# A change to a kernel

A Trainium2 kernel in raw Bass. Each change is traced through the code before it is run; then its result is given, and at the end why.

## The inputs

From the reference program:

~~~python
D_MODEL = 1024
BATCH = 1
SEQ = 512
DEPTH = 1
RWKV_HEAD = 64
D_RWKV = D_MODEL // 2
N_RWKV_HEADS = D_RWKV // RWKV_HEAD
DECAY_LORA = 64
AAA_LORA = 64
GATE_LORA = 160
LN_X_EPS = 64e-5
D_CONV = D_MODEL // 2
CONV_WIDTH = 3
N_MEM = 256
N_XHEADS = 4
XHEAD_DIM = D_MODEL // N_XHEADS
D_FF = 4 * D_MODEL
RMS_EPS = 1e-6
SPLITS = (D_RWKV, D_RWKV, D_RWKV, DECAY_LORA, AAA_LORA, GATE_LORA,
          D_CONV, D_CONV, D_CONV,
          D_MODEL, D_MODEL)
D_IN = sum(SPLITS)
RWKV_COLS = 3 * D_RWKV + DECAY_LORA + AAA_LORA + GATE_LORA
HEAD_DIM = 64
N_Q_HEADS = 8
N_KV_HEADS = 2
GQ = N_Q_HEADS // N_KV_HEADS
WINDOW = 128
BLOCK = 128
ROPE_THETA = 10000.0
D_A = N_Q_HEADS * HEAD_DIM
D_KV = N_KV_HEADS * HEAD_DIM
CHUNK = 128
N_GROUPS = 4
D_B = D_MODEL // 2
GROUP_W = D_B // N_GROUPS
EPS = 1e-6
NEG = -1e30
SPLIT_SIZES = [D_A, D_KV, D_KV, D_A,
               D_B, D_B, D_B,
               2 * D_MODEL]
SPLIT_IDX = [int(s) for s in np.cumsum(SPLIT_SIZES)[:-1]]
def setup_inputs(seed=0):
    out = dict(first_inputs(seed))
    for name, value in second_inputs(seed + 1).items():
        if name != "x":
            out[name + "_2"] = value
    return out
def setup_inputs(seed=0):
    import zlib
    import numpy as np
    out = dict(_drawn_inputs(seed))
    spreads = {}
    factors = {'b_gate': 8.0,
     'w_lora_w': 8.0,
     'a0': 5.54,
     'k_k': 4.368,
     'k_a': 3.78,
     'ln_x_w': 3.972,
     'ln_x_b': 8.0,
     'norm_xattn': 8.0,
     'norm_mem': 7.122,
     'g_post_2': 4.049,
     'sinks_2': 8.0,
     'ln_v_g_2': 7.999,
     'ln_v_b_2': 34.478,
     'b_s_2': 2.737,
     'norm_mlp': 3.776}
    for name, (base, spread) in spreads.items():
        noise = np.random.default_rng([zlib.crc32(name.encode()), seed]).standard_normal(out[name].shape)
        drawn = base * np.exp(spread * noise) if base else spread * noise
        out[name] = __import__('jax').numpy.asarray(drawn.astype(out[name].dtype))
    for name, factor in factors.items():
        out[name] = (out[name] * factor).astype(out[name].dtype)
    return out
~~~

## The kernel

This version passes the check below. Parts that the changes do not touch are left out, as marked.

~~~python
import concourse.bass as bass
from concourse import mybir
from concourse.alu_op_type import AluOpType as ALU
import numpy as np
F32, F32R, I32 = mybir.dt.float32, mybir.dt.float32r, mybir.dt.int32
ACT = mybir.ActivationFunctionType
AX = mybir.AxisListType
S = 512
D = 1024
NP = 128
KT = D // NP
N_MEM = 256
HEADS, HD = 8, 64
HALF = D // 2
FT = HALF // NP
L = 64
NC = S // L
# ... lines 18 to 23 left out
TB = S * 4
N_RW = 15
# ... lines 26 to 29 left out
VECS = [("norm_mix", 8), ("b_gate", 16), ("mu", 15), ("a0", 4), ("k_k", 4), ("k_a", 4), ("r_k", 4),
# ... lines 31 to 38 left out
N_VEC = _n
# ... lines 40 to 47 left out
N_MAT = _n
# ... lines 49 to 80 left out
W = 3
# ... lines 82 to 90 left out
RW = (12, 13, 14, 0, 4, 8, 1, 5, 9, 2, 6, 10, 3, 7, 11)
RW_ALONE, RW_LORA = 4, 8
# ... lines 93 to 99 left out
class Panels:
    def __init__(self, begin, step, end):
        self.begin, self.step, self.end, self.i, self.k = begin, step, end, 0, 0
    def steps(self, count):
        for _ in range(count):
            if self.k == 0:
                self.begin(self.i)
            self.step(self.i, self.k)
            self.k += 1
            if self.k == KT:
                self.leave()
    def multiply(self):
        self.begin(self.i)
        for k in range(KT):
            self.step(self.i, k)
# ... lines 115 to 120 stand in the diff
        for k in range(KT):
            self.step(self.i, k)
            self.step(self.i + 1, k)
        self.leave()
        self.leave()
# ... lines 126 to 129 left out
def build(nc, x_in, mem_in, panels, ada_w, vec_in, mat_in, win_in, lora_in, pos_in, sink_in, ws_in,
# ... lines 131 to 146 left out
    xT = place("xT", [NP, KT, S], r_x)
    opA = [place(f"opA_{p}", [NP, KT, S], r_opA + n * KT * TB, F32R) for n, p in enumerate(("hi", "lo"))]
    opB = [place(f"opB_{p}", [NP, KT, S], r_opB + n * KT * TB, F32R) for n, p in enumerate(("hi", "lo"))]
    WB = KT * NP * 4
    w_raw = [place(f"w_raw{j}", [NP, KT, NP], r_w + 2 * j * WB) for j in range(W)]
    w_lo = [place(f"w_lo{j}", [NP, KT, NP], r_w + 2 * j * WB, F32R) for j in range(W)]
    w_hi = [place(f"w_hi{j}", [NP, KT, NP], r_w + (2 * j + 1) * WB, F32R) for j in range(W)]
    P = place("P", [NP, N_IN2, S], r_p)
    rstd = place("rstd", [NP, S], r_rstd)
    pad = [place(f"pad{j}", [NP, S + 2], r_pad + j * (S + 8) * 4) for j in range(2)]
    tmp = [place(f"tmp{j}", [NP, S], r_tmp + j * TB) for j in range(2)]
    sq = [place(f"sq{j}", [NP, S], r_sq + j * TB) for j in range(2)]
    acc = place("acc", [NP, S], r_acc)
    acc2, r1 = place("acc2", [NP, S], r_pad), place("rstd_first", [NP, S], r_pad + TB)
    mats = place("mats", [NP, N_MAT], r_mat)
    vecs = place("vecs", [NP, N_VEC], r_vec)
# ... lines 163 to 165 left out
    lw = place("lora_w", [65, HALF], r_p + 15 * TB)
    la = place("lora_a", [NP, HALF], r_p + 16 * TB)
    lg = [place("lora_g0", [NP, HALF], r_p + 17 * TB), place("lora_g1", [32, HALF], r_p + 18 * TB)]
    th = place("tanh_wd", [65, S], r_p + 19 * TB)
    XSQ = GATE0 + 4
# ... lines 171 to 173 left out
    aa = place("a", [NP, FT, S], r_a)
    gg = place("g", [NP, FT, S], r_g)
    AR = place("AR", [NP, NC, 2 * L], r_x)
    BKt = place("BK_t", [NP, NC, NP], r_x + 4096)
    GT = place("GT", [NP, NC, 2, 2 * L], r_x + 8192)
    kk, t_b, kp, pinv = (place(f"work{n}", [NP, S], r_x + 8192 + n * TB) for n in range(4))
    BK = place("BK", [NP, NC, 2 * L], r_sg)
    At = place("A_t", [NP, NC, L], r_sg)
    UV = place("UV", [NP, NC, NP], r_sg + 4096)
    X = place("X", [NP, NC, L], r_p + 12 * TB)
# ... lines 184 to 188 left out
    y, ysq = place("y", [NP, S], r_p + 12 * TB), place("y_squared", [NP, S], r_p + 13 * TB)
    vs = place("v_copy", [NP, S], r_sq + TB)
    Pb = place("P_chunk", [NP, NC, L + 1], r_pb)
# ... lines 192 to 228 left out
    bank = [nc.alloc_psum_tensor(f"bank{b}", [NP, S], F32) for b in range(8)]
    def mat(name):
        a, w = MAT[name]
        return mats[:, a:a + w]
    def vec(name, m=0):
        c = m + COL[name]
        return vecs[:, c:c + 1]
    def c8(ap):
        return ap.rearrange("p (c l) -> p c l", c=NC)
    def wide(name, n):
        a, w = MAT[name]
        return mats[:, a:a + w].unsqueeze(1).broadcast_to([NP, n, w])
    def tiled(ap):
        return ap.rearrange("(k p) n -> p k n", p=NP)
# ... lines 243 to 258 stand in the diff
    mem_hi, mem_lo, mem_squared, mem_summed = (sem("mem_high"), sem("mem_low"), sem("mem_squared"), sem("mem_summed"))
    squared, summed, cleared = sem("tile_squared"), sem("squares_summed"), sem("sum_cleared")
    summed2 = sem("squares2_summed")
    mean_done, var_done, root_done, rstd_done = sem("mean_multiplied"), sem("variance"), sem("root"), sem("rstd")
    sum_v = sem("x_squares_on_vector")
    shifted, rw_done = sem("shift_difference"), sem("rw_tile")
    ones, th_one, lora_act = sem("ones"), sem("tanh_ones_row"), sem("lora_activation")
# ... lines 266 to 281 stand in the diff
        sem("a_turned"), sem("a_copied"))
    y_mm, y_done, x_mm, xt_level, x_level = (sem("y_multiplied"), sem("y_masked"), sem("x_multiplied"),
                                             sem("xt_level"), sem("x_level"))
    z_mm, z_done, wt_mm, wt_done = sem("z_multiplied"), sem("z_copied"), sem("wt_multiplied"), sem("wt_copied")
# ... lines 286 to 294 stand in the diff
        sem("scores_exp"), sem("exp_reciprocal"), sem("probs_made"))
    turn_mm, pt_a, pt_v, weigh_mm = sem("probs_turned"), sem("probs_t_act"), sem("probs_t_vector"), sem("heads_weighed")
# ... lines 297 to 310 left out
    def tensor_program():
        pe = nc.tensor
        def mm(o, lhsT, rhs, start=True, stop=True):
            return pe.matmul(o, lhsT, rhs, start=start, stop=stop, skip_group_check=True)
# ... lines 315 to 322 stand in the diff
            j = i % 2
# ... lines 324 to 334 stand in the diff
            mm(o, w_hi[w][:, k, :], lo[:, k, 0:n], False, False)
            ins = mm(o, w_lo[w][:, k, :], hi[:, k, 0:n], False, end)
            if k == KT - 1:
                ins.then_inc(multiplied, 1)
        p = Panels(begin, step, lambda i: None)
        def mean(sums, n):
            mm(bank[7][:, 0:n], mat("mean"), sums[:, 0:n]).then_inc(mean_done, 1)
        def token_sums(sums, dst):
            for q in range(S // NP):
                ins = mm(dst[:, q:q + 1], sums[:, q * NP:(q + 1) * NP], mat("mean")[:, 0:1])
            ins.then_inc(tok_mm, 1)
        def token_spread(wide_, ps, n):
            pe.wait_ge(tok_wide, n)
# ... lines 348 to 360 stand in the diff
            mm(bank[2 + t % 2][:, :], th[:, t * NP:(t + 1) * NP], lw[:, :]).then_inc(lora_mm, 1)
        def rate(f):
            if f >= 2:
                pe.wait_ge(a_done, f - 1)
            mm(bank[4 + f % 2][:, :], la[64:128, f * NP:(f + 1) * NP], P[64:128, 12, :]).then_inc(lora_mm, 1)
        def out_gate(f):
            if f >= 2:
                pe.wait_ge(g_done, f - 1)
            mm(bank[6 + f % 2][:, :], lg[0][:, f * NP:(f + 1) * NP], P[:, 13, :], True, False)
            mm(bank[6 + f % 2][:, :], lg[1][:, f * NP:(f + 1) * NP], P[0:32, 14, :], False, True).then_inc(lora_mm, 1)
# ... lines 371 to 376 left out
        pe.wait_ge(lora_in_s, 64)
        pe.wait_ge(th_one, 1)
# ... lines 379 to 387 left out
        p.steps(4)
        rate(2)
# ... lines 390 to 395 stand in the diff
        out_gate(2)
        out_gate(3)
        p.steps(4)
        pe.wait_ge(sg_done, FT)
# ... lines 400 to 405 left out
        def head_columns(sq_in, sums_ps):
            for q in range(S // NP):
                ins = mm(sums_ps[:, 2 * q:2 * q + 2], sq_in[:, q * NP:(q + 1) * NP], mat("head_sum")[:, 0:NP:HD])
            ins.then_inc(col_mm, 1)
        def head_spread(src, ps, n):
            pe.wait_ge(col_wide, n)
            for q in range(S // NP):
                ins = turn(ps[:, q * NP:(q + 1) * NP], src[:, q * NP:(q + 1) * NP])
# ... lines 414 to 425 stand in the diff
                    for lo, hi in HH:
# ... lines 427 to 433 stand in the diff
            ins.then_inc(xt_mm, 1)
            pe.wait_ge(bo1_done, f + 1)
            mm(bank[2][:, :], mat("head_sum"), t_b[:, :]).then_inc(bo_mm, 1)
            pe.wait_ge(ar2_done, f + 1)
            pe.wait_ge(b3_done, f + 1)
            for r in range(2):
                bb = ((6, 7), (2, 3))[r]
                if r:
                    pe.wait_ge(bo3_done, f + 1)
                for q in range(4):
                    for h, (lo, hi) in enumerate(HH):
                        ins = mm(bank[bb[h]][:, q * NP:(q + 1) * NP], BK[lo:hi, 4 * r + q, :], AR[lo:hi, 4 * r + q, :])
                ins.then_inc(gt_mm, 1)
            pe.wait_ge(xt_done, f + 1)
            pe.wait_ge(abt_done, f + 1)
# ... lines 449 to 504 left out
            for c in range(NC):
# ... lines 506 to 519 left out
                if c < NC - 1:
                    for lo, hi in HH:
                        ins = mm(bank[bs][lo:hi, 0:L], BKt[:, c, lo:hi], UV[:, c, lo:hi])
                    ins.then_inc(s_mm, 1)
                for lo, hi in HH:
                    mm(bank[6][lo:hi, c * L:(c + 1) * L], st[c % 2][lo:hi, :], AR[lo:hi, c, L:2 * L], c == 0, False)
                for h, (lo, hi) in enumerate(HH):
                    ins = mm(bank[6][lo:hi, c * L:(c + 1) * L], UV[:, c, lo:hi], GT[:, c, h, L:2 * L], False, c == NC - 1)
                ins.then_inc(o_mm, 1)
                p.steps(F_CHAIN)
            p.steps(1)
# ... lines 531 to 537 stand in the diff
            p.steps(F_WKV_END)
        p.to("mix")
        p.multiply()
        pe.wait_ge(mem_summed, 1 + KT)
        mean(mem_sum, N_MEM)
# ... lines 543 to 549 stand in the diff
        for j in range(2):
            pe.wait_ge(left[j], (FIRST["xo"] + 1 - j) // 2)
# ... lines 552 to 570 left out
        for h in range(XH):
# ... lines 572 to 583 left out
            for d in range(2):
                if h:
                    pe.wait_ge(op_lo, OPERAND["xo"] + 2 * (h - 1) + d + 1)
                for mt in range(2):
                    c = h * XD + d * NP
                    ins = mm(bank[6 + d][:, :], vtm[:, mt, c:c + NP], pT[n][:, mt, :], mt == 0, mt == 1)
# ... lines 590 to 596 stand in the diff
        def ada_columns(part):
            for c in range(KT * part, KT * (part + 1)):
                ins = mm(bank[2 + part][:, c:c + 1], ada_sum[:, c * NP:(c + 1) * NP], mat("mean")[:, 0:1])
# ... lines 600 to 606 stand in the diff
        ada_columns(0)
        token_spread(rstd, bank[5], 1)
# ... lines 609 to 612 left out
        def rotate(n, t):
            if n >= 2:
                pe.wait_ge(rope_sin, n - 1)
            mm(bank[6 + n % 2][:, :], mat("rotate"), P[:, t, :]).then_inc(rot_mm, 1)
        p.multiply()
        for i in range(FIRST["ub"] - 2, FIRST["ub"]):
            pe.wait_ge(left[i % 2], left_after(i))
# ... lines 620 to 682 left out
        for g in range(4):
            for n in range(4):
                ins = mm(bank[2 + g][:, n * NP:(n + 1) * NP], vn[:, n, g * NP:(g + 1) * NP], wst[:, g, :])
# ... lines 686 to 692 stand in the diff
        ac = nc.scalar
        def act(o, i, f, **kw):
# ... lines 695 to 709 stand in the diff
            act(w_hi[w][:, :, :], w_raw[w][:, :, :], ACT.Copy).then_inc(hi_made, 1)
        def step(i, k):
            if k == K_HIGH and i + 2 < N_PANELS:
# ... lines 713 to 719 stand in the diff
            j = i % 2
            ac.wait_ge(left[j], left_after(i))
            act(P[:, gate_tile(g), :], tmp[j][:, :], ACT.Sigmoid, bias=vec("b_gate", g)).then_inc(gate_done, 1)
        def end(i):
# ... lines 724 to 729 left out
            elif name in ("merge", "merge2"):
                base = 0 if name == "merge" else KT
                ac.wait_ge(merge_sum, base + m + 1)
# ... lines 733 to 739 stand in the diff
                act(opB[0][:, m, :], tmp[j][:, :], ACT.Square).then_inc(op_hi, 1)
# ... lines 741 to 747 stand in the diff
                act(tmp[j][:, :], xT[:, m, :], ACT.Square, scale=vec("norm_final", m)).then_inc(squared, 1)
            elif name in ("ub", "vb"):
                ac.wait_ge(multiplied, i + 1)
                act(P[:, (UB if name == "ub" else VB) + m, :], bank[j][:, :], ACT.Gelu).then_inc(left[j], 1)
            elif name in ("za", "zb"):
                ac.wait_ge(multiplied, i + 1)
                if m >= 2 or name == "zb":
                    ac.wait_ge(left[j], left_before(i))
                act(tmp[j][:, :], bank[j][:, :], ACT.Sigmoid).then_inc(silu_half, 1)
            elif name == "gates2":
                ac.wait_ge(multiplied, i + 1)
                if m == 12:
                    ac.wait_ge(weigh_mm, 2 * XH + 4)
                act(P[:, G2 + m, :], bank[j][:, :], ACT.Sigmoid).then_inc(left[j], 1)
# ... lines 762 to 768 stand in the diff
            ac.wait_ge(var_done, n)
            act(v, v, ACT.Sqrt).then_inc(root_done, 1)
# ... lines 771 to 790 stand in the diff
        def decay(t):
            ac.wait_ge(lora_mm, t + 1)
            act(sg[:, t, :], bank[2 + t % 2][:, :], ACT.Sigmoid).then_inc(sg_done, 1)
        def rate(f):
            ac.wait_ge(lora_mm, FT + f + 1)
            act(aa[:, f, :], bank[4 + f % 2][:, :], ACT.Sigmoid, bias=vec("a0", f)).then_inc(a_done, 1)
# ... lines 797 to 808 left out
        for f in range(FT):
# ... lines 810 to 836 left out
            for c in range(NC):
                ac.wait_ge(u_mm, NC * f + c + 1)
                act(UV[0:L, c, 0:64], bank[2][0:L, 0:L], ACT.Copy).then_inc(u_a, 1)
                if c < NC - 1:
                    ac.wait_ge(st_done, (NC - 1) * f + c)
                    if c == 0:
                        ac.wait_ge(state_zero, f + 1)
                    act(st_p[:, :], st[c % 2][:, :], ACT.Copy, scale=Pb[:, c, L:L + 1]).then_inc(sp_done, 1)
                p.steps(2 * F_CHAIN)
            ac.wait_ge(o_mm, NC * f + NC)
            act(y[:, :], bank[6][:, :], ACT.Copy).then_inc(y1_done, 1)
            p.steps(1 + F_TAIL)
            head_root(2 * f + 2)
            p.steps(F_TAIL2)
            ac.wait_ge(y6_done, f + 1)
# ... lines 852 to 858 stand in the diff
        ac.wait_ge(multiplied, FIRST["merge"])
        for f in range(FT):
            act(opA[0][:, f, :], gg[:, f, :], ACT.Copy).then_inc(op_hi, 1)
        for f in range(FT):
            ac.wait_ge(conv_done, 5 * f + 5)
            act(opA[0][:, 4 + f, :], P[:, CONV0 + 3 * f, :], ACT.Copy).then_inc(op_hi, 1)
        def memory_parts(ms):
            ac.wait_ge(mem_here, 16)
            for m in ms:
                act(memo[0][:, m, :], memT[:, m, :], ACT.Copy, scale=vec("norm_mem", m)).then_inc(mem_hi, 1)
                if m >= 4:
                    ac.wait_ge(mem_summed, m - 2)
                act(mem_sq[m % 4][:, :], memT[:, m, :], ACT.Square).then_inc(mem_squared, 1)
# ... lines 872 to 969 left out
        for n in range(4):
            ac.wait_ge(vt_mm, 5 + n + 1)
            act(vn[:, n, :], bank[2 + n][:, :], ACT.Copy).then_inc(vt_done, 1)
# ... lines 973 to 976 left out
        for g in range(4):
            ac.wait_ge(sv_step, 4 + 2 * g + 2)
            act(opB[0][:, 4 + g, :], tmp[g % 2][:, :], ACT.Copy).then_inc(op_hi, 1)
# ... lines 980 to 982 left out
    def gpsimd_program():
        gp = nc.gpsimd
        def tt(o, a, b, op):
# ... lines 986 to 995 stand in the diff
            tt(to, to, part, ALU.add).then_inc(sums, 1)
        def end(i):
            name, m = PANELS[i]
            j = i % 2
            if name == "rw":
                gp.wait_ge(left[j], left_after(i))
                if m == 0:
                    gp.wait_ge(cleared, CLEAR["pad"])
                tt(tmp[j][:, :], pad[j][:, 0:S], pad[j][:, 1:S + 1], ALU.subtract).then_inc(shifted, 1)
            elif name in ("mix", "xo", "out2"):
# ... lines 1006 to 1012 stand in the diff
                    gp.wait_ge(ada_step, k + 1)
                    load(ada_rows[k % 2], ada_in[k % 2][:, :], ada_w[(k + 2) * NP:(k + 3) * NP, :])
# ... lines 1015 to 1036 stand in the diff
            if f:
                gp.wait_ge(st_done, (NC - 1) * f)
                gp.wait_ge(o_mm, NC * f)
# ... lines 1040 to 1048 stand in the diff
        gp.wait_ge(conv_done, 20)
        gp.memset(mem_sum[:, :], 0.0).then_inc(mem_summed, 1)
        def memory_sums(ms):
            for m in ms:
                accumulate(mem_sum[:, :], mem_sq[m % 4][:, :], (mem_squared, m + 1), mem_summed, m + 2)
        p.multiply()
        memory_sums(range(0, 4))
        p.leave()
        p.steps(3 * KT)
        p.multiply()
# ... lines 1059 to 1062 left out
        gp.wait_ge(mean_done, 3)
# ... lines 1064 to 1113 left out
        gp.memset(acc[:, :], 0.0).then_inc(cleared, 1)
        p.to(None)
        gp.wait_ge(x3_made, KT)
        for n, k in enumerate((0, 2, 4)):
            gp.wait_ge(sv_step, 12 + k + 1)
            tt(xT[:, k, :], xT[:, k, :], P[:, k, :], ALU.add).then_inc(last_add, 1)
    def vector_program():
        ve = nc.vector
        def tt(o, a, b, op):
            return ve.tensor_tensor(o, a, b, op)
        def ts(o, a, s1, op0, s2=None, op1=None):
            if op1 is None:
                return ve.tensor_scalar(o, a, s1, None, op0)
            return ve.tensor_scalar(o, a, s1, s2, op0, op1)
        def stt(o, a, s, b, op0, op1):
# ... lines 1129 to 1135 stand in the diff
            if k == 0:
                ve.wait_ge(silu_c, 2)
                ts(ada_sum[:, :], ada_in[0][:, :], silc[:, 0:1], ALU.mult).then_inc(ada_step, 1)
            else:
                ve.wait_ge(ada_step, k)
                stt(ada_sum[:, :], ada_in[k % 2][:, :], silc[:, k:k + 1], ada_sum[:, :], ALU.mult,
                    ALU.add).then_inc(ada_step, 1)
        def step(i, k):
            if k == K_LOW and i + 2 < N_PANELS:
                low(i + 2)
# ... lines 1146 to 1148 left out
        def low_part(op, m, src, n):
            ve.wait_ge(op_hi, n)
            tt(op[1][:, m, :], src, op[0][:, m, :].bitcast(F32), ALU.subtract).then_inc(op_lo, 1)
# ... lines 1152 to 1167 stand in the diff
                    tt(P[:, CONV0 + 3 * f + e, :], ps, rstd[:, :], ALU.mult).then_inc(left[j], 1)
                else:
# ... lines 1170 to 1172 left out
                    tt(tmp[j][:, :], ps, rstd[:, :], ALU.mult).then_inc(left[j], 1)
            elif name == "gate":
                ve.wait_ge(gate_done, 12 if m == 0 else 12 + m - 1)
                tt(tmp[j][:, :], ps, rstd[:, :], ALU.mult).then_inc(left[j], 1)
                u = pad[j]
                cb, cc, cx = (P[:, CONV0 + 3 * m + n, :] for n in range(3))
                ve.wait_ge(left[(FIRST["wkv"] + 20) % 2], left_after(FIRST["wkv"] + 20))
# ... lines 1180 to 1221 left out
            elif name == "ub":
                ve.wait_ge(tok_spread, 2)
                for k in range(2 * m, 2 * m + 2):
                    stt(xT[:, k, :], xT[:, k, :], vec("norm_final", k), bank[6][:, :], ALU.mult, ALU.mult).then_inc(x3_made, 1)
            elif name in ("za", "zb"):
                ve.wait_ge(silu_half, (0 if name == "za" else 4) + m + 1)
                tt(P[:, (ZA if name == "za" else ZB) + m, :], ps, tmp[j][:, :], ALU.mult).then_inc(left[j], 1)
            elif name == "out2":
                ve.wait_ge(squared, 5 * KT + m + 1)
                ts(P[:, m, :], ps, gate2[:, m:m + 1], ALU.mult).then_inc(left[j], 1)
        p = Panels(lambda i: None, step, end)
        def inv_root(dst, src, n):
            ve.wait_ge(mean_done, n)
            ts(dst, src, 1.0, ALU.mult, EPS, ALU.add).then_inc(var_done, 1)
# ... lines 1236 to 1256 stand in the diff
            ve.tensor_copy(gg[:, f, :], bank[6 + f % 2][:, :]).then_inc(g_done, 1)
        def decay_sums(f):
            ve.wait_ge(lora_mm, 3 * FT + f + 1)
# ... lines 1260 to 1272 left out
        def head_inv_root(cols_ps, dst, scale, op, eps, n):
            ve.wait_ge(col_mm, n)
            ts(head_cols, cols_ps[:, 0:2 * S // NP], scale, ALU.mult, eps, op).then_inc(col_var, 1)
# ... lines 1276 to 1278 left out
            ve.tensor_copy(dst[:, :].rearrange("p (q h) -> p q h", h=HD),
                           head_cols.unsqueeze(2).broadcast_to([NP, 2 * S // NP, HD])).then_inc(col_wide, 1)
        for f in range(FT):
            rt, kt, vt, at_ = P[:, f, :], P[:, f + 4, :], P[:, f + 8, :], aa[:, f, :]
            ve.wait_ge(rw_done, 6 + 3 * f)
# ... lines 1284 to 1315 stand in the diff
            ve.wait_ge(vcopy_done, f + 1)
            tt(rt, bank[2][:, :], vt, ALU.mult).then_inc(bo3_done, 1)
            for r in range(2):
                ve.wait_ge(gt_mm, 2 * f + r + 1)
                for h in range(2):
                    tt(GT[:, 4 * r:4 * r + 4, h, :], bank[((6, 7), (2, 3))[r][h]][:, :].rearrange("p (a l) -> p a l", a=4),
                       wide("chunk_mask", 4), ALU.mult).then_inc(gt_done, 1)
            ve.wait_ge(bkt_mm, 2 * f + 2)
            ve.wait_ge(at_mm, f + 1)
            ve.tensor_copy(At[:, :, :], c8(bank[2][:, :])).then_inc(at_done, 1)
            for n, s in enumerate(LEVELS[1:]):
# ... lines 1327 to 1344 left out
            ve.tensor_copy(Z[:, :, :], c8(bank[6][:, :])).then_inc(z_done, 1)
            p.steps(F_Z)
            for c in range(NC):
# ... lines 1348 to 1350 left out
                if c < NC - 1:
# ... lines 1352 to 1356 left out
                    stt(st[1 - c % 2][:, :], bank[4 + c % 2][:, 0:L], Pb[:, c, L:L + 1], st_p[:, :], ALU.mult,
                        ALU.add).then_inc(st_done, 1)
# ... lines 1359 to 1367 stand in the diff
            ve.wait_ge(col_spread, 2 * f + 2)
            tt(y[:, :], y[:, :], bank[4][:, :], ALU.mult).then_inc(y6_done, 1)
            p.steps(F_WKV_END)
        for j in range(2):
            ve.memset(pad[j][:, 0:2], 0.0)
        p.to("merge")
        for f in range(FT):
            low_part(opA, f, gg[:, f, :], OPERAND["merge"] + f + 1)
        for f in range(FT):
# ... lines 1377 to 1600 left out
        ts(head_cols[:, 0:4], bank[7][:, 0:4], EPS, ALU.add).then_inc(tok_var, 1)
        token_reciprocal(head_cols[:, 0:4], 2)
        token_wide(head_cols[:, 0:4], rstd)
        ve.wait_ge(tok_spread, 3)
        for k in range(KT):
            tt(P[:, k, :], P[:, k, :], bank[6][:, :], ALU.mult).then_inc(sv_step, 1)
            if k not in (0, 2, 4):
                ve.wait_ge(sv_step, 12 + k + 1)
                tt(xT[:, k, :], xT[:, k, :], P[:, k, :], ALU.add).then_inc(last_add_v, 1)
    def sync_program():
        sy = nc.sync
        for i in range(N_PANELS):
# ... lines 1613 to 1618 stand in the diff
            else:
                sy.wait_ge(last_add_v, (0, 1, 0, 2, 0, 3, 4, 5)[k])
            sy.dma_start(out[k * NP:(k + 1) * NP, :], xT[:, k, :]).then_inc(stored, 16)
        sy.wait_ge(stored, 16 * KT)
# ... lines 1623 to 1632 left out
def layout(i):
    w_in = i["w_in"][0]
    rw = np.concatenate([w_in[:, 0:1824], np.zeros((D, N_RW * NP - 1824), w_in.dtype)], axis=1)
    rw = panelled(rw)[list(RW)]
    rest = panelled(w_in[:, 1824:])
    conv, gates = rest[0:12], rest[12:28]
    mixed = []
# ... lines 1640 to 1648 left out
    q, k, v, za, ub, vb, zb, gl = (w2[:, a:b] for a, b in zip(o[:-1], o[1:]))
# ... lines 1650 to 1655 left out
    mu = np.concatenate([i["mu_shift"][0], np.zeros(N_RW * NP - 1824, np.float32)])
# ... lines 1657 to 1666 left out
    vec = np.concatenate([tiles_of(parts[n]) for n, _ in VECS], axis=1)
    lora = np.concatenate([i["w_lora_w"][0], i["w0"][0][None], i["w_lora_a"][0], i["w_lora_g"][0]], axis=0)
    wide = lambda v: np.broadcast_to(np.asarray(v).reshape(1, -1), (NP, np.asarray(v).size))
# ... lines 1670 to 1687 left out
~~~

## The check

Each version is built for the chip and then run in the instruction-level simulator with its race detector on. The run must end, and the outputs must be finite and agree with the reference within bounds. A version can fail by a data race, a semaphore race, a deadlock, NaN or inf, wrong values, a read of memory that it has not written, or a refusal by the build. The simulator fills memory that was never written with NaN and refuses most reads of bytes that still belong to an earlier tile. The race detector takes semaphore waits and drains, with what follows from them, as order. Queue order serves between TensorE's matmuls and transposes, except in the row-tile case below; on another engine it does not order a compute instruction's write after an earlier compute instruction's read, whatever the distance. It also counts as data races, when nothing orders them, two engines on one PSUM bank and 32-partition quadrant, reads included; two matmuls from different row tiles of one tiling mode into one bank and quadrant; and two Pool instructions in which different Q7 cores both read or both write the same 16 partitions, the cores being counted from each operand's start partition. A wait on an engine's compute instruction covers its earlier compute instructions. Most reads of SBUF or PSUM bytes last written under another tensor's name are refused, padding included.

## Change 1, to the kernel above

~~~diff
--- before.py
+++ after.py
@@ -115,6 +115,8 @@
     def leave(self):
         self.end(self.i)
         self.i, self.k = self.i + 1, 0
+    def past(self, i):
+        self.i = i
     def pair(self):
         self.begin(self.i)
         self.begin(self.i + 1)
@@ -243,16 +245,21 @@
     def gate_tile(g):
         return GATE0 + g if g < 3 * FT else g - 3 * FT
     sem = nc.alloc_semaphore
-    const_in, lora_in_s, x_again, mem_here, ada_rows = (sem("constants_here"), sem("lora_here"), sem("x_here_again"),
-                                                        sem("mem_here"), [sem(f"ada_rows{n}") for n in range(2)])
-    x_here = [sem(f"x_here{q}") for q in range(4)]
+    vecs_here, mats_here, lora_in_s, x_again, mem_here, ada_rows = (
+        sem("vectors_here"), sem("matrices_here"), sem("lora_here"), sem("x_here_again"), sem("mem_here"),
+        [sem(f"ada_rows{n}") for n in range(2)])
+    x_here = [sem(f"x_tile{k}_here") for k in range(KT)]
     pos_here, sink_here, gating_here, stored = (sem("positions_here"), sem("sinks_and_masks_here"),
                                                 sem("gating_weights_here"), sem("output_stored"))
     raw_here = [sem(f"raw_panel_in_slot{j}") for j in range(W)]
     hi_made, lo_made, multiplied = sem("panel_high_made"), sem("panel_low_made"), sem("panel_multiplied")
     left = [sem(f"bank{j}_left") for j in range(2)]
+    def made(i):
+        return i + 2
+    def bank_of(i):
+        return (0, 1, 6, 7)[i] if i < RW_ALONE else i % 2
     def left_before(i):
-        return i // 2
+        return i // 2 if i >= RW_ALONE + 2 else 1
     def left_after(i):
         return i // 2 + 1
     op_hi, op_lo = sem("operand_high"), sem("operand_low")
@@ -266,16 +273,16 @@
     lora_mm, sg_done, a_done, g_done, cum_done = (sem("lora_multiplied"), sem("decay_sigmoid"), sem("a_made"),
                                                   sem("g_made"), sem("decay_sums"))
     gate_done, conv_done = sem("gate_tile"), sem("conv_step")
-    kk_done, kksq_done, pb_done, pinv_done = sem("kk"), sem("kk_squared"), sem("p_chunk"), sem("p_inverse")
+    kk_done, pb_done, pinv_done = sem("kk_and_square"), sem("p_chunk"), sem("p_inverse")
     col_mm, col_var, col_root, col_rec, col_wide, col_spread = (
         sem("head_columns"), sem("head_variance"), sem("head_root"), sem("head_reciprocal"), sem("head_columns_wide"),
         sem("head_columns_spread"))
-    b1_done, b2_pool, ar2_done, vcopy_done, state_zero = (sem("b_product"), sem("b_scaled"), sem("r_decayed"),
-                                                          sem("v_copied"), sem("state_zeroed"))
-    ar0_done, ar1_done, b2_done, kp1_done, kp2_done, b3_done, bo1_done = (
-        sem("a_decayed"), sem("a_normed"), sem("b_normed"), sem("k_gain"), sem("k_made"), sem("k_scaled"), sem("bonus_in"))
-    ab_mm, x1_done, x2_done, abt_done, xt_mm, xt_done, bo_mm, bo3_done = (
-        sem("ab_multiplied"), sem("x_masked"), sem("x_start"), sem("abt_copied"), sem("x_turned"), sem("xt_start"),
+    bp_done, ar2_done, vcopy_done, state_zero = (sem("b_product_and_scaled"), sem("r_decayed"), sem("v_copied"),
+                                                 sem("state_zeroed"))
+    ar_done, b2_done, kp_done, b3_done, bo1_done = (
+        sem("a_decayed_and_normed"), sem("b_normed"), sem("k_gain_and_made"), sem("k_scaled"), sem("bonus_in"))
+    ab_mm, x_made, abt_done, xt_mm, xt_done, bo_mm, bo3_done = (
+        sem("ab_multiplied"), sem("x_masked_and_started"), sem("abt_copied"), sem("x_turned"), sem("xt_start"),
         sem("bonus_summed"), sem("bonus_made"))
     gt_mm, gt_done, bkt_mm, bkt_done, uv_mm, uv_done, at_mm, at_done = (
         sem("g_multiplied"), sem("g_masked"), sem("bk_turned"), sem("bk_copied"), sem("v_turned"), sem("v_in_uv"),
@@ -286,9 +293,9 @@
     u_mm, u_a, u_v, sp_done, s_mm, st_done, o_mm = (sem("u_multiplied"), sem("u_head0"), sem("u_head1"),
                                                     sem("state_scaled"), sem("state_product"), sem("state_made"),
                                                     sem("output_multiplied"))
-    y1_done, ysum_mm, y2_done, y3_done, y6_done, y7_done, y8_done, y9_done = (
-        sem("y_out"), sem("y_summed"), sem("y_centred"), sem("y_squared"), sem("y_normed"), sem("y_affine"),
-        sem("y_bonus"), sem("y_gated"))
+    y1_done, ysum_mm, yc_done, y6_done, y7_done, yg_done = (
+        sem("y_out"), sem("y_summed"), sem("y_centred_and_squared"), sem("y_normed"), sem("y_affine"),
+        sem("y_bonus_and_gated"))
     merge_sum = sem("merge_summed")
     vt_mm, vt_done, score_mm, max_done, negmax, exp_done, rec_done, prob_done = (
         sem("v_mem_turned"), sem("v_mem_copied"), sem("scores_multiplied"), sem("scores_max"), sem("scores_negmax"),
@@ -315,8 +322,8 @@
         def turn(o, i):
             return pe.transpose(o, i, mat("ident"))
         def begin(i):
-            pe.wait_ge(lo_made, i + 1)
-            if i >= 2:
+            pe.wait_ge(lo_made, made(i) if i else 1)
+            if i >= RW_ALONE:
                 pe.wait_ge(left[i % 2], left_before(i))
         def step(i, k):
             name, m = PANELS[i]
@@ -324,11 +331,13 @@
             two = name in TWO
             if m == 0 and name in NEEDS:
                 pe.wait_ge(op_lo, OPERAND[NEEDS[name]] + k + 1)
+            if i == 0 and k == KT // 2:
+                pe.wait_ge(lo_made, made(0))
             if name == "kv" and m == 0:
                 pe.wait_ge(mem_lo, k + 1)
             hi, lo = memo if name == "kv" else opB if name in ("mix", "xo", "merge2") or name[:4] == "down" else opA
             n = N_MEM if name == "kv" else S
-            o = bank[2 + j if two and k >= KT // 2 else j][:, 0:n]
+            o = bank[2 + j if two and k >= KT // 2 else bank_of(i)][:, 0:n]
             first, end = k % (KT // 2 if two else KT) == 0, (k + 1) % (KT // 2 if two else KT) == 0
             w = i % W
             mm(o, w_hi[w][:, k, :], hi[:, k, 0:n], first, False)
@@ -348,13 +357,11 @@
             for q in range(S // NP):
                 ins = turn(ps[:, q * NP:(q + 1) * NP], wide_[:, q * NP:(q + 1) * NP])
             ins.then_inc(tok_spread, 1)
-        p.multiply()
-        pe.wait_ge(sum_v, 4)
-        pe.wait_ge(summed, 2)
-        mm(bank[7][:, :], mat("mean"), P[:, XSQ, :], True, False)
-        mm(bank[7][:, :], mat("mean"), P[:, XSQ + 5, :], False, True).then_inc(mean_done, 1)
-        p.leave()
-        p.steps((RW_ALONE - 1) * KT)
+        p.steps(2 * KT + 2)
+        pe.wait_ge(mats_here, 16)
+        pe.wait_ge(sum_v, KT - 1)
+        mm(bank[4][:, :], mat("mean"), P[:, XSQ, :]).then_inc(mean_done, 1)
+        p.steps((RW_ALONE - 2) * KT - 2)
         def decay(t):
             if t >= 2:
                 pe.wait_ge(sg_done, t - 1)
@@ -390,6 +397,8 @@
         rate(3)
         p.steps(4)
         pe.wait_ge(lora_act, 3)
+        for j in range(2):
+            pe.wait_ge(left[j], 2)
         out_gate(0)
         out_gate(1)
         p.steps(4)
@@ -414,12 +423,12 @@
             ins.then_inc(col_spread, 1)
         for f in range(FT):
             p.steps(F_START)
-            pe.wait_ge(kksq_done, f + 1)
+            pe.wait_ge(kk_done, 2 * f + 2)
             head_columns(t_b, bank[2])
             p.steps(F_NORM)
             head_spread(t_b, bank[3], 2 * f + 1)
             p.steps(F_AB)
-            pe.wait_ge(ar1_done, f + 1)
+            pe.wait_ge(ar_done, 2 * f + 2)
             pe.wait_ge(b2_done, f + 1)
             for dst, left_, right in ((3, AR, BK), (4, BK, AR)):
                 for c in range(NC):
@@ -427,7 +436,7 @@
                         ins = mm(bank[dst][lo:hi, c * L:(c + 1) * L], left_[lo:hi, c, 0:L], right[lo:hi, c, 0:L])
                 ins.then_inc(ab_mm, 1)
             p.steps(F_X)
-            pe.wait_ge(x2_done, f + 1)
+            pe.wait_ge(x_made, 2 * f + 2)
             for c in range(NC):
                 for lo, hi in HH:
                     ins = mm(bank[5][lo:hi, c * L:(c + 1) * L], X[lo:hi, c, :], mat("ident")[lo:hi, lo:hi])
@@ -531,7 +540,7 @@
             pe.wait_ge(y1_done, f + 1)
             mm(bank[2][:, :], mat("head_sum"), y[:, :]).then_inc(ysum_mm, 1)
             p.steps(F_TAIL)
-            pe.wait_ge(y3_done, f + 1)
+            pe.wait_ge(yc_done, 2 * f + 2)
             head_columns(ysq, bank[3])
             p.steps(F_TAIL2)
             head_spread(ysq, bank[4], 2 * f + 2)
@@ -543,7 +552,7 @@
         p.leave()
         p.to("q")
         p.multiply()
-        pe.wait_ge(summed, 2 + KT)
+        pe.wait_ge(summed, KT)
         mean(acc, S)
         p.leave()
         p.to("xo")
@@ -590,7 +599,7 @@
                 ins.then_inc(weigh_mm, 1)
         p.to("up0")
         p.multiply()
-        pe.wait_ge(summed, 2 + 2 * KT)
+        pe.wait_ge(summed, 2 * KT)
         mean(acc, S)
         p.leave()
         p.to("qkv")
@@ -600,7 +609,7 @@
             ins.then_inc(ada_mm, 1)
         pe.wait_ge(ada_step, KT)
         ada_columns(1)
-        pe.wait_ge(summed, 2 + 3 * KT)
+        pe.wait_ge(summed, 3 * KT)
         token_sums(acc, bank[7])
         pe.wait_ge(summed2, KT)
         token_sums(acc2, bank[6])
@@ -686,7 +695,7 @@
             ins.then_inc(sv_mm, 1)
         p.steps(F2_LAST)
         p.to(None)
-        pe.wait_ge(summed, 2 + 4 * KT)
+        pe.wait_ge(summed, 4 * KT)
         token_sums(acc, bank[7])
         token_spread(rstd, bank[6], 3)
     def scalar_program():
@@ -695,15 +704,9 @@
             return ac.activation(o, i, f, **kw)
         def load(s, o, i):
             ac.dma_start(o, i).then_inc(s, 16)
-        load(const_in, vecs[:, :], vec_in)
-        load(const_in, mats[:, :], mat_in)
-        for q in (0, 2):
-            load(x_here[q], xT[:, 2 * q:2 * q + 2, :], tiled(x_in)[:, 2 * q:2 * q + 2, :])
-        load(lora_in_s, lw[:, :], lora_in[0:65, :])
-        load(lora_in_s, la[64:128, :], lora_in[65:129, :])
-        load(lora_in_s, lg[0][:, :], lora_in[129:257, :])
-        load(lora_in_s, lg[1][:, :], lora_in[257:289, :])
-        ac.wait_ge(const_in, 32)
+        load(vecs_here, vecs[:, :], vec_in)
+        for k in (0, 2, 5):
+            load(x_here[k], xT[:, k, :], x_in[k * NP:(k + 1) * NP, :])
         def high(i):
             w = i % W
             ac.wait_ge(raw_here[w], 16 * (i // W + 1))
@@ -713,7 +716,7 @@
                 high(i + 2)
         def square_parts(name, m, base, src, j, gain):
             act(opA[0][:, m, :], src, ACT.Copy, scale=gain).then_inc(op_hi, 1)
-            if base + m >= 4:
+            if base + m >= 2:
                 ac.wait_ge(summed, base + m - 1)
             act(sq[j][:, :], src, ACT.Square).then_inc(squared, 1)
         def gate(i, g):
@@ -733,7 +736,7 @@
                 act((opB if name == "merge" else opA)[0][:, m, :], tmp[j][:, :], ACT.Copy).then_inc(op_hi, 1)
             elif name in ("mix", "xo"):
                 ac.wait_ge(left[j], left_after(i))
-                square_parts(name, m, 2 + (0 if name == "mix" else KT), xT[:, m, :], j,
+                square_parts(name, m, 0 if name == "mix" else KT, xT[:, m, :], j,
                              vec("norm_xattn" if name == "mix" else "norm_mlp", m))
             elif name[:2] == "up":
                 ac.wait_ge(left[j], left_after(i))
@@ -741,7 +744,7 @@
             elif name == "down3":
                 ac.wait_ge(left[j], left_after(i))
                 if m >= 2:
-                    ac.wait_ge(summed, 2 + 2 * KT + m - 1)
+                    ac.wait_ge(summed, 2 * KT + m - 1)
                 act(sq[j][:, :], xT[:, m, :], ACT.Square).then_inc(squared, 1)
                 if m >= 2:
                     ac.wait_ge(summed2, m - 1)
@@ -762,7 +765,7 @@
             elif name == "out2":
                 ac.wait_ge(multiplied, i + 1)
                 if m >= 2:
-                    ac.wait_ge(summed, 2 + 3 * KT + m - 1)
+                    ac.wait_ge(summed, 3 * KT + m - 1)
                 act(sq[j][:, :], bank[j][:, :], ACT.Square).then_inc(squared, 1)
         p = Panels(lambda i: None, step, end)
         def root(v, n):
@@ -771,20 +774,34 @@
         def head_root(n):
             ac.wait_ge(col_var, n)
             act(head_cols, head_cols, ACT.Sqrt).then_inc(col_root, 1)
-        high(0)
-        for k in range(KT):
-            ac.wait_ge(x_here[k // 2], 16)
+        def x_hi(k):
+            ac.wait_ge(x_here[k], 16)
             act(opA[0][:, k, :], xT[:, k, :], ACT.Copy, scale=vec("norm_mix", k)).then_inc(op_hi, 1)
+        def x_square(k):
+            act(P[:, XSQ + k, :], xT[:, k, :], ACT.Square).then_inc(squared, 1)
+        ac.wait_ge(raw_here[0], 16)
+        for h in range(2):
+            d = slice(h * KT // 2, (h + 1) * KT // 2)
+            act(w_hi[0][:, d, :], w_raw[0][:, d, :], ACT.Copy).then_inc(hi_made, 1)
+            if h == 0:
+                ac.wait_ge(vecs_here, 16)
+            x_hi(h)
+        for k in range(2, KT - 1):
+            x_hi(k)
         high(1)
-        p.multiply()
-        for k in (0, 5, 1, 2, 6, 3, 7, 4):
-            act(P[:, XSQ + k, :], xT[:, k, :], ACT.Square).then_inc(squared, 1)
+        x_hi(KT - 1)
+        for k in range(4):
+            x_square(k)
+        high(2)
+        for k in range(4, KT):
+            x_square(k)
+        high(3)
         root(rstd[:, :], 1)
-        p.leave()
-        p.steps(KT)
+        high(4)
         ac.wait_ge(rw_done, 1)
         act(th[0:64, :], P[0:64, 12, :], ACT.Tanh).then_inc(lora_act, 1)
-        p.steps(2 * KT)
+        high(5)
+        p.past(RW_ALONE)
         ac.wait_ge(rw_done, 3)
         act(P[:, 13, :], P[:, 13, :], ACT.Sigmoid).then_inc(lora_act, 1)
         act(P[0:32, 14, :], P[0:32, 14, :], ACT.Sigmoid).then_inc(lora_act, 1)
@@ -852,7 +869,7 @@
             act(y[:, :], y[:, :], ACT.Identity, scale=vec("ln_x_w", f), bias=vec("ln_x_b", f)).then_inc(y7_done, 1)
             p.steps(F_WKV_END)
         load(x_again, xT[:, :, :], tiled(x_in))
-        ac.wait_ge(y9_done, FT)
+        ac.wait_ge(yg_done, 2 * FT)
         ac.wait_ge(vcopy_done, FT)
         load(mem_here, memT[:, :, :], tiled(mem_in))
         p.to("merge")
@@ -986,10 +1003,17 @@
             return gp.tensor_tensor(o, a, b, op)
         def load(s, o, i):
             gp.dma_start(o, i).then_inc(s, 16)
-        for q in (1, 3):
-            load(x_here[q], xT[:, 2 * q:2 * q + 2, :], tiled(x_in)[:, 2 * q:2 * q + 2, :])
+        for k in (3, 6):
+            load(x_here[k], xT[:, k, :], x_in[k * NP:(k + 1) * NP, :])
         for j in range(2):
             gp.memset(pad[j][:, 0:1], 0.0).then_inc(cleared, 1)
+        for k in (5, 6, 7):
+            gp.wait_ge(x_here[k], 16)
+        load(mats_here, mats[:, :], mat_in)
+        load(lora_in_s, lw[:, :], lora_in[0:65, :])
+        load(lora_in_s, la[64:128, :], lora_in[65:129, :])
+        load(lora_in_s, lg[0][:, :], lora_in[129:257, :])
+        load(lora_in_s, lg[1][:, :], lora_in[257:289, :])
         def accumulate(to, part, squares, sums, n):
             gp.wait_ge(squares[0], squares[1])
             gp.wait_ge(sums, n - 1)
@@ -1006,7 +1030,7 @@
                 n = {"mix": 0, "xo": KT, "out2": 3 * KT}[name] + m
                 if m == 0:
                     gp.wait_ge(cleared, CLEAR[name])
-                accumulate(acc[:, :], sq[j][:, :], (squared, KT + n + 1 + (KT if name == "out2" else 0)), summed, 3 + n)
+                accumulate(acc[:, :], sq[j][:, :], (squared, KT + n + 1 + (KT if name == "out2" else 0)), summed, 1 + n)
             elif name in ADA_AT and m % 2:
                 k = ada_part(name, m)
                 if k + 2 < KT:
@@ -1015,22 +1039,18 @@
             elif name == "down3":
                 if m == 0:
                     gp.wait_ge(cleared, CLEAR["x3_gained"])
-                accumulate(acc[:, :], sq[j][:, :], (squared, 3 * KT + 2 * m + 1), summed, 3 + 2 * KT + m)
+                accumulate(acc[:, :], sq[j][:, :], (squared, 3 * KT + 2 * m + 1), summed, 1 + 2 * KT + m)
                 accumulate(acc2[:, :], tmp[j][:, :], (squared, 3 * KT + 2 * m + 2), summed2, 1 + m)
         p = Panels(lambda i: None, lambda i, k: None, end)
-        p.multiply()
-        for n, k in enumerate((6, 7)):
-            accumulate(P[:, XSQ + 5, :], P[:, XSQ + k, :], (squared, (5, 7)[n]), summed, n + 1)
-        p.leave()
-        p.steps((RW_LORA - 1) * KT)
+        p.steps(RW_LORA * KT)
         gp.memset(Pb[:, :, 0:1], 1.0).then_inc(ones, 1)
         for f in range(FT):
-            gp.wait_ge(kk_done, f + 1)
+            gp.wait_ge(kk_done, 2 * f + 1)
             gp.wait_ge(a_done, f + 1)
-            tt(BK[:, :, 0:L], c8(kk[:, :]), c8(aa[:, f, :]), ALU.mult).then_inc(b1_done, 1)
-            gp.wait_ge(b1_done, f + 1)
+            tt(BK[:, :, 0:L], c8(kk[:, :]), c8(aa[:, f, :]), ALU.mult).then_inc(bp_done, 1)
+            gp.wait_ge(bp_done, 2 * f + 1)
             gp.wait_ge(pinv_done, f + 1)
-            tt(BK[:, :, 0:L], BK[:, :, 0:L], c8(pinv[:, :]), ALU.mult).then_inc(b2_pool, 1)
+            tt(BK[:, :, 0:L], BK[:, :, 0:L], c8(pinv[:, :]), ALU.mult).then_inc(bp_done, 1)
             gp.wait_ge(pb_done, f + 1)
             tt(AR[:, :, L:2 * L], c8(P[:, f, :]), Pb[:, :, 1:L + 1], ALU.mult).then_inc(ar2_done, 1)
             gp.tensor_copy(vs[:, :], P[:, 8 + f, :]).then_inc(vcopy_done, 1)
@@ -1040,9 +1060,9 @@
             gp.memset(st[0][:, :], 0.0).then_inc(state_zero, 1)
             p.steps(F_WKV - F_WKV_END)
             gp.wait_ge(y7_done, f + 1)
-            tt(y[:, :], y[:, :], P[:, f, :], ALU.add).then_inc(y8_done, 1)
-            gp.wait_ge(y8_done, f + 1)
-            tt(gg[:, f, :], gg[:, f, :], y[:, :], ALU.mult).then_inc(y9_done, 1)
+            tt(y[:, :], y[:, :], P[:, f, :], ALU.add).then_inc(yg_done, 1)
+            gp.wait_ge(yg_done, 2 * f + 1)
+            tt(gg[:, f, :], gg[:, f, :], y[:, :], ALU.mult).then_inc(yg_done, 1)
             p.steps(F_WKV_END)
         p.to("merge")
         gp.memset(acc[:, :], 0.0).then_inc(cleared, 1)
@@ -1129,7 +1149,7 @@
             return ve.scalar_tensor_tensor(o, a, s, b, op0, op1)
         def low(i):
             w = i % W
-            ve.wait_ge(hi_made, i + 1)
+            ve.wait_ge(hi_made, made(i))
             tt(w_lo[w][:, :, :], w_raw[w][:, :, :], w_hi[w][:, :, :].bitcast(F32), ALU.subtract).then_inc(lo_made, 1)
         def modulation(k):
             ve.wait_ge(ada_rows[k % 2], 16 * (k // 2 + 1))
@@ -1152,16 +1172,23 @@
         def low_gained(op, m, src, gain, n):
             ve.wait_ge(op_hi, n)
             stt(op[1][:, m, :], src, gain, op[0][:, m, :].bitcast(F32), ALU.mult, ALU.subtract).then_inc(op_lo, 1)
+        def normed(i):
+            j = i % 2
+            ve.wait_ge(multiplied, i + 1)
+            tt(pad[j][:, 1:S + 1], bank[bank_of(i)][:, :], rstd[:, :], ALU.mult).then_inc(left[j], 1)
+        def mixed(i):
+            j = i % 2
+            ve.wait_ge(shifted, i + 1)
+            stt(P[:, RW[i], :], tmp[j][:, :], vec("mu", RW[i]), pad[j][:, 1:S + 1], ALU.mult, ALU.add).then_inc(rw_done, 1)
         def end(i):
             name, m = PANELS[i]
             j = i % 2
             ps = bank[j][:, :]
-            if name not in ("ub", "vb", "gates2"):
+            if name not in ("rw", "ub", "vb", "gates2"):
                 ve.wait_ge(multiplied, i + 1)
             if name == "rw":
-                tt(pad[j][:, 1:S + 1], ps, rstd[:, :], ALU.mult).then_inc(left[j], 1)
-                ve.wait_ge(shifted, m + 1)
-                stt(P[:, RW[m], :], tmp[j][:, :], vec("mu", RW[m]), pad[j][:, 1:S + 1], ALU.mult, ALU.add).then_inc(rw_done, 1)
+                normed(i)
+                mixed(i)
             elif name == "wkv":
                 f, e = divmod(m, 6)
                 if e < 3:
@@ -1236,21 +1263,45 @@
             ve.wait_ge(root_done, n)
             ve.reciprocal(dst, dst).then_inc(rstd_done, 1)
             ve.wait_ge(rstd_done, n)
-        ve.wait_ge(const_in, 32)
-        low(0)
-        for k in range(KT):
-            ve.wait_ge(x_here[k // 2], 16)
+        def x_lo(k):
+            ve.wait_ge(x_here[k], 16)
             low_gained(opA, k, xT[:, k, :], vec("norm_mix", k), k + 1)
+        def x_sum(k):
+            ve.wait_ge(squared, k + 1)
+            ve.wait_ge(sum_v, k - 1)
+            tt(P[:, XSQ, :], P[:, XSQ, :], P[:, XSQ + k, :], ALU.add).then_inc(sum_v, 1)
+        ve.memset(th[64:65, :], 1.0).then_inc(th_one, 1)
+        ve.wait_ge(raw_here[0], 16)
+        ve.wait_ge(vecs_here, 16)
+        for h in range(2):
+            d = slice(h * KT // 2, (h + 1) * KT // 2)
+            ve.wait_ge(hi_made, h + 1)
+            tt(w_lo[0][:, d, :], w_raw[0][:, d, :], w_hi[0][:, d, :].bitcast(F32), ALU.subtract).then_inc(lo_made, 1)
+            x_lo(h)
+        for k in range(2, KT - 1):
+            x_lo(k)
         low(1)
-        p.multiply()
-        for n, k in enumerate((1, 2, 3, 4)):
-            ve.wait_ge(squared, (3, 4, 6, 8)[n])
-            ve.wait_ge(sum_v, n)
-            tt(P[:, XSQ, :], P[:, XSQ, :], P[:, XSQ + k, :], ALU.add).then_inc(sum_v, 1)
-        inv_root(rstd[:, :], bank[7][:, :], 1)
-        ve.memset(th[64:65, :], 1.0).then_inc(th_one, 1)
-        p.leave()
-        p.steps((RW_ALONE - 1) * KT)
+        x_lo(KT - 1)
+        for k in range(1, 5):
+            x_sum(k)
+        low(2)
+        for k in range(5, KT):
+            x_sum(k)
+        low(3)
+        inv_root(rstd[:, :], bank[4][:, :], 1)
+        normed(0)
+        low(4)
+        mixed(0)
+        normed(1)
+        ve.wait_ge(rw_done, 1)
+        normed(2)
+        mixed(1)
+        mixed(2)
+        low(5)
+        ve.wait_ge(rw_done, 2)
+        normed(3)
+        mixed(3)
+        p.past(RW_ALONE)
         p.steps(16)
         def out_gate(f):
             ve.wait_ge(lora_mm, 2 * FT + f + 1)
@@ -1284,32 +1335,32 @@
             if f:
                 ve.wait_ge(o_mm, NC * f)
             ts(kk[:, :], kt, vec("k_k", f), ALU.mult).then_inc(kk_done, 1)
-            ve.wait_ge(kk_done, f + 1)
-            tt(t_b[:, :], kk[:, :], kk[:, :], ALU.mult).then_inc(kksq_done, 1)
+            ve.wait_ge(kk_done, 2 * f + 1)
+            tt(t_b[:, :], kk[:, :], kk[:, :], ALU.mult).then_inc(kk_done, 1)
             p.steps(F_START)
             head_inv_root(bank[2], t_b, 1.0, ALU.max, 1e-24, 2 * f + 1)
             ve.wait_ge(pb_done, f + 1)
             ve.wait_ge(ones, 1)
-            stt(AR[:, :, 0:L], c8(kk[:, :]), -1.0, Pb[:, :, 0:L], ALU.mult, ALU.mult).then_inc(ar0_done, 1)
+            stt(AR[:, :, 0:L], c8(kk[:, :]), -1.0, Pb[:, :, 0:L], ALU.mult, ALU.mult).then_inc(ar_done, 1)
             ve.wait_ge(a_done, f + 1)
-            ts(kp[:, :], at_, -1.0, ALU.add, vec("k_a", f), ALU.mult).then_inc(kp1_done, 1)
+            ts(kp[:, :], at_, -1.0, ALU.add, vec("k_a", f), ALU.mult).then_inc(kp_done, 1)
             p.steps(F_NORM)
             ve.wait_ge(col_spread, 2 * f + 1)
-            ve.wait_ge(ar0_done, f + 1)
-            tt(AR[:, :, 0:L], AR[:, :, 0:L], c8(bank[3][:, :]), ALU.mult).then_inc(ar1_done, 1)
-            ve.wait_ge(b2_pool, f + 1)
+            ve.wait_ge(ar_done, 2 * f + 1)
+            tt(AR[:, :, 0:L], AR[:, :, 0:L], c8(bank[3][:, :]), ALU.mult).then_inc(ar_done, 1)
+            ve.wait_ge(bp_done, 2 * f + 2)
             tt(BK[:, :, 0:L], BK[:, :, 0:L], c8(bank[3][:, :]), ALU.mult).then_inc(b2_done, 1)
-            ve.wait_ge(kp1_done, f + 1)
-            stt(kp[:, :], kp[:, :], 1.0, kt, ALU.add, ALU.mult).then_inc(kp2_done, 1)
-            ve.wait_ge(kp2_done, f + 1)
+            ve.wait_ge(kp_done, 2 * f + 1)
+            stt(kp[:, :], kp[:, :], 1.0, kt, ALU.add, ALU.mult).then_inc(kp_done, 1)
+            ve.wait_ge(kp_done, 2 * f + 2)
             ve.wait_ge(pinv_done, f + 1)
             tt(BK[:, :, L:2 * L], c8(kp[:, :]), c8(pinv[:, :]), ALU.mult).then_inc(b3_done, 1)
             stt(t_b[:, :], rt, vec("r_k", f), kp[:, :], ALU.mult, ALU.mult).then_inc(bo1_done, 1)
             p.steps(F_AB)
             ve.wait_ge(ab_mm, 2 * f + 1)
-            tt(X[:, :, :], c8(bank[3][:, :]), wide("level1", NC), ALU.mult).then_inc(x1_done, 1)
-            ve.wait_ge(x1_done, f + 1)
-            tt(X[:, :, :], X[:, :, :], wide("eye", NC), ALU.add).then_inc(x2_done, 1)
+            tt(X[:, :, :], c8(bank[3][:, :]), wide("level1", NC), ALU.mult).then_inc(x_made, 1)
+            ve.wait_ge(x_made, 2 * f + 1)
+            tt(X[:, :, :], X[:, :, :], wide("eye", NC), ALU.add).then_inc(x_made, 1)
             p.steps(F_X)
             ve.wait_ge(bo_mm, f + 1)
             ve.wait_ge(ar2_done, f + 1)
@@ -1359,9 +1410,9 @@
                 p.steps(F_CHAIN)
             p.steps(1)
             ve.wait_ge(ysum_mm, f + 1)
-            stt(y[:, :], bank[2][:, :], -1.0 / HD, y[:, :], ALU.mult, ALU.add).then_inc(y2_done, 1)
-            ve.wait_ge(y2_done, f + 1)
-            tt(ysq[:, :], y[:, :], y[:, :], ALU.mult).then_inc(y3_done, 1)
+            stt(y[:, :], bank[2][:, :], -1.0 / HD, y[:, :], ALU.mult, ALU.add).then_inc(yc_done, 1)
+            ve.wait_ge(yc_done, 2 * f + 1)
+            tt(ysq[:, :], y[:, :], y[:, :], ALU.mult).then_inc(yc_done, 1)
             p.steps(F_TAIL)
             head_inv_root(bank[3], ysq, 1.0 / HD, ALU.add, LNX_EPS, 2 * f + 2)
             p.steps(F_TAIL2)
@@ -1613,6 +1664,9 @@
             if i >= W:
                 sy.wait_ge(multiplied, i - W + 1)
             sy.dma_start(w_raw[i % W][:, :, :].rearrange("p k n -> p (k n)"), panels[i, :, :]).then_inc(raw_here[i % W], 16)
+            if i == 0:
+                for k in (1, 4, 7):
+                    sy.dma_start(xT[:, k, :], x_in[k * NP:(k + 1) * NP, :]).then_inc(x_here[k], 16)
         for k in range(KT):
             if k in (0, 2, 4):
                 sy.wait_ge(last_add, k // 2 + 1)
~~~

### Trace

1. Hunks in order.
- `Panels.past` sets the panel index.
- `const_in` splits into `vecs_here` and `mats_here`; `x_here` becomes 8 semaphores. `made(i)=i+2` and `bank_of` are new: panels 0..3 use banks 0, 1, 6, 7. `left_before` changes.
- Semaphores are merged: `kk_done`, `bp_done`, `ar_done`, `kp_done`, `x_made`, `yc_done`, `yg_done`.
- TensorE: `begin` and `step` waits, mean moved to bank 4 after 2*KT+2 steps, `out_gate` waits on `left`, new counts for merged semaphores, `summed` counts lowered by 2.
- ScalarE: loads moved away, panel 0 high part in halves, squares in order 0..7, `high(1..5)` by hand, then `past(4)`.
- Pool: x tiles 3 and 6, `mats`, the lora loads, XSQ sums removed, merged counts.
- VectorE: `normed`, `mixed`, `x_lo`, `x_sum`, panels 0..3 by hand, merged counts.
- Sync: x tiles 1, 4, 7 after panel 0.

2. Is each x tile loaded once and waited for? ScalarE loads 0, 2, 5; Pool 3, 6; sync 1, 4, 7. All eight have their own semaphore, and `x_hi(k)` and `x_lo(k)` both wait `x_here[k]` 16. Closed.

3. Do `hi_made` and `lo_made` agree with `made`? Panel 0 increments each twice, every later panel once, so after panel i the count is i+2. TensorE `begin(0)` waits `lo_made` 1, step k=4 waits 2, and the first half covers k 0..3. `w_lo[0]` shares bytes with `w_raw[0]`: VectorE overwrites half h after `hi_made` h+1, when ScalarE has read that half. The other half is untouched. VectorE waits `raw_here[0]` 16 and `vecs_here` 16. Closed.

4. Does the hand-ordered start deadlock? ScalarE: `x_hi` 0..6, `high(1)`, `x_hi(7)`; VectorE: `x_lo` 0..6, `low(1)` (`hi_made` 3), `x_lo(7)`. `x_sum(4)` needs `squared` 5, which comes after `high(2)`; slot 2's first DMA has no wait, so this progresses. `low(2)` gives `lo_made` 4 and panel 2 begins. `high(3)` needs the DMA of panel 3, thus `multiplied` 1, which needs only `op_lo` 8 and `lo_made` 2. `low(3)` needs `hi_made` 5, reachable. TensorE then has `sum_v` 7 (x_sum 1..7) and `mats_here` 16, and issues the mean. `root` follows `var_done`; `high(4)` needs `multiplied` 2; `low(4)` needs `hi_made` 6; `mixed(0)` gives `rw_done` 1; tanh, then `high(5)` needs `multiplied` 3. No cycle here.

5. Are the squares summed properly? `x_sum(k)` waits `squared` k+1, squares now run in index order, and `sum_v` k-1 orders the read-modify-write of `P[:, XSQ, :]`. Seven additions give all eight squares.

6. Could `pad` or `tmp` be overwritten early? `normed(2)` writes `pad[0]` after `rw_done` 1, so `mixed(0)` has read it, and Pool's read is covered by `shifted` 1. Pool's `end(2)` writes `tmp[0]` after `left[0]` 2, which covers `mixed(0)`. `normed(3)` waits `rw_done` 2. `normed(4)` writes `pad[0]` after `mixed(2)`: `mixed(3)` waited `shifted` 4, which needs `left[1]` 2 from `normed(3)`, an instruction later than `mixed(2)`. Ordered.

7. Banks. Panel 4 into bank 0 waits `left[0]` 1 (`normed(0)`), panel 5 `left[1]` 1, panel 6 `left[0]` 3. `out_gate` on banks 6 and 7 waits both `left` at 2, meaning panels 2 and 3 were read. Bank 4's mean is read before `rw_done` 1; `rate(0)` reads P tile 12, whose ordering wait stands in left-out lines 379 to 387. No fault is visible there.

8. Step counts. TensorE: 18+14=32 steps, four panels. `past(4)` leaves ScalarE and VectorE at panel 4 with parts made through 5, so the step for panel 4 makes 6. Pool runs 8 panels as before.

9. `summed` without its first two: mix n=0..7 waits `summed` n and gives n+1; the mean waits 8, then 16, 24, 32. The `sq` reuse wait at index n is n-1, the count after tile n-2. Squared thresholds 9, 3*KT+2m+1 and 5*KT+m+1 still match. Closed.

10. Merged semaphores, f=0.
- `kk_done`: `ts` gives 1, VectorE and Pool wait 1, the square gives 2, TensorE waits 2. Good.
- `bp_done`: Pool gives 1, waits 1, gives 2; VectorE waits 2 before scaling BK. Good.
- `kp_done`: `ts` gives 1, wait 1, `stt` gives 2, wait 2. Good.
- `x_made`: 1, wait 1, 2; TensorE waits 2. Good.
- `yc_done` and `yg_done`: wait 2f+1 between the pair, and 2f+2 or 2*FT outside. Good.

11. `ar_done`, f=0. VectorE issues `stt(AR[:, :, 0:L], ..., Pb[:, :, 0:L], ...).then_inc(ar_done, 1)`, giving 1. Then comes `ve.wait_ge(ar_done, 2 * f + 2)`, which is 2, directly ahead of `tt(AR[:, :, 0:L], AR[:, :, 0:L], c8(bank[3][:, :]), ALU.mult).then_inc(ar_done, 1)`. Does anything else raise it? The name is new in this diff, so unchanged left-out lines cannot use it, and the diff shows only these two increments, both on VectorE. The wait needs the increment of the instruction behind it. The old wait was `ar0_done, f + 1`, met by the `stt` alone; the matching value would be 1. VectorE's stream stops here for ever.

12. Consequences: TensorE's `pe.wait_ge(ar_done, 2 * f + 2)` before the `ab_mm` products is never met either, and the panel loops behind it stop on all engines.

13. Weighing. The startup rework closes on its waits and shows no race before this point. The `ar_done` wait is certain on every schedule, in the first pass of the `f` loop. The forecast is a deadlock, with VectorE stuck at `ar_done` 2 while the count stands at 1. An unseen race in the left-out lines is the smaller possibility.

Verdict before the run: it deadlocks (chance of passing: 2 in 100).

### Result

The version passed the check. It also gave the right result on a Trainium2 chip.

## Why change 1 passed

A near version failed with a data race:

~~~text
RaceCondition: Single-core race (core 0)
WRITE(pad1_66) without proper synchronization with prior op READ(pad1_66) which is DVE instruction #29, but this WRITE is only synchronized with DVE instructions through #28.
[cut]
~~~

From that version to this one:

~~~diff
--- before.py
+++ after.py
@@ -1299,4 +1299,5 @@
         mixed(2)
         low(5)
+        ve.wait_ge(rw_done, 2)
         normed(3)
         mixed(3)
~~~

VectorE runs panels 0 to 3 by hand, and panels 1 and 3 share `pad[1]`. `mixed(1)` reads `pad[1][:, 1:S + 1]`; `normed(3)` later writes it. The line between them is `ve.wait_ge(rw_done, 2)`: `mixed(0)` makes `rw_done` 1 and `mixed(1)` makes it 2, so that read has finished.

The near version lacks only this line. Its message names a write of `pad1_66` against a read by DVE instruction #29, ordered only through #28. The pair is likely `normed(3)` against `mixed(1)`, with `normed(2)` as #28. That fits the printed waits: `mixed(2)` waits `shifted` 3, Pool's third subtraction waited `left[0]` 2, and that came from `normed(2)`, just before `mixed(1)`. `low(5)` waits `hi_made` 7, and ScalarE had waited only `rw_done` 1, so it adds nothing. The deciding rule, that queue order on such an engine does not order a write after an earlier read, comes from the check's text and the message.

The merged `ar_done` also holds: the wait between its two VectorE increments is `2 * f + 1`, met by the `stt` at 1 for f=0, and TensorE waits `2 * f + 2`.

The trace in hindsight. Step 11 went wrong. It quoted VectorE's wait as `ve.wait_ge(ar_done, 2 * f + 2)`. The wait before the second `AR` product is for `2 * f + 1`; `2 * f + 2` is TensorE's wait before the `ab_mm` products, and also the value of the neighbouring `bp_done` wait. The value was taken over without being held against the producer and consumer pattern that step 10 had just counted for `kp_done` and `x_made`: 1, wait 1, 2. With the first `stt` at 1 the wait is met, the `tt` gives 2, and TensorE goes on. Step 12 and the deadlock in step 13 fall with it; the passing version has no such fault.

Step 6 did reach the risky place and named `rw_done` 2 before `normed(3)`, but it did not say that this is the only order after the read in `mixed(1)`, and step 13 did not weigh it.

To carry over. When two semaphores are merged into one that counts twice per round, pair each wait with its own engine's position: the wait between the increments needs the odd count, the consumer after both the even one. When a double-buffered loop is reordered by hand, find for each rewrite of a buffer the wait that covers its last read on the same engine.
